# A change to a kernel

A Trainium2 kernel in raw Bass. Each change is traced through the code before it is run; then its result is given, and at the end why.

## The inputs

From the reference program:

~~~python
D_MODEL = 1024
BATCH = 1
SEQ = 256
DEPTH = 1
GDN_HEADS = 8
GDN_DK = 128
GDN_DV = 128
GDN_CONV = 4
GDN_CHUNK = 64
DIL_PATTERN = ((128, 1), (512, 4), (2048, 16))
DIL_HEADS_PER_GROUP = 4
DIL_HD = 128
DIL_BLOCK = 128
N_EXPERTS = 64
TOP_K = 8
N_GROUPS = 8
TOPK_GROUPS = 4
D_EXPERT = 256
D_SHARED = 256
ROUTE_SCALE = 2.5
MOE_TOKEN_BLOCK = 512
EPS = 1e-6
GDN_QK_W = GDN_HEADS * GDN_DK
GDN_V_W = GDN_HEADS * GDN_DV
N_DIL_GROUPS = len(DIL_PATTERN)
DIL_HEADS = N_DIL_GROUPS * DIL_HEADS_PER_GROUP
DIL_W = DIL_HEADS * DIL_HD
DIL_OUT_W = DIL_HEADS_PER_GROUP * DIL_HD
SPLIT_WIDTHS = (GDN_QK_W, GDN_QK_W, GDN_V_W, GDN_V_W, GDN_HEADS, GDN_HEADS,
                DIL_W, DIL_W, DIL_W, D_MODEL, D_MODEL)
IN_W = sum(SPLIT_WIDTHS)
SPLIT_OFFSETS = tuple(sum(SPLIT_WIDTHS[:i + 1]) for i in range(len(SPLIT_WIDTHS) - 1))
DEPTH_2 = 2
N_MIXERS = 2
N_META = 16
N_HEADS = 8
HEAD_DIM = D_MODEL // (2 * N_HEADS)
V_DIM = 2 * HEAD_DIM
CONV_WIDTH = 3
CONV_GROUPS = 8
def setup_inputs(seed=0):
    out = dict(first_inputs(seed))
    for name, value in second_inputs(seed + 1).items():
        if name != "x":
            out[name + "_2"] = value
    return out
def setup_inputs(seed=0):
    import zlib
    import numpy as np
    out = dict(_drawn_inputs(seed))
    spreads = {}
    factors = {'dil_q_norm_g': 3.562, 'dil_k_norm_g': 3.084}
    for name, (base, spread) in spreads.items():
        noise = np.random.default_rng([zlib.crc32(name.encode()), seed]).standard_normal(out[name].shape)
        drawn = base * np.exp(spread * noise) if base else spread * noise
        out[name] = __import__('jax').numpy.asarray(drawn.astype(out[name].dtype))
    for name, factor in factors.items():
        out[name] = (out[name] * factor).astype(out[name].dtype)
    return out
~~~

## The kernel

This version passes the check below. Parts that the changes do not touch are left out, as marked.

~~~python
from contextlib import ExitStack
import concourse.bass as bass
import numpy as np
from concourse import mybir
ALU = mybir.AluOpType
ACT = mybir.ActivationFunctionType
AX = mybir.AxisListType
F32 = mybir.dt.float32
F32R = mybir.dt.float32r
P = 128
D = 1024
KB = 8
# ... lines 13 to 37 left out
LEVELS = [1, 2, 4, 8, 16, 32, 64]
# ... lines 39 to 88 left out
KEYS_AT = {SLOTS.index((p, 1)): p for p in range(4)}
# ... lines 90 to 118 left out
PLAN = stream_plan()
AT = {key: n for n, key in enumerate(PLAN)}
# ... lines 121 to 124 left out
    at, before, count, held, touched, dense = {}, {}, [0] * RAW, [None] * RAW, list(range(-RAW, 0)), ("w_eg", "w_eu", "w_ed")
# ... lines 126 to 156 left out
STATS = [("x", T, "ADPADPAD"), ("r1", T, "ADPADPAD"), ("r2", L, "AAAAAAAA"), ("m0", LATE, "ADPADPDA"), ("a0", LATE, "AAAAAAAA"),
         ("d0", LATE, "ADPADPAD"), ("b0", LATE, "AAAAAAAA"), ("m1", T, "ADPADPDA"), ("a1", T, "AAAAAAAA"), ("d1", T, "ADPADPAD")]
SI = {s[0]: i for i, s in enumerate(STATS)}
def square_counts():
    at, out = {"A": 0, "D": 0, "P": 0}, {}
# ... lines 162 to 215 left out
LV = LEVELS[1:]
def event_tables():
# ... lines 218 to 256 left out
    for d in range(2):
        lists[f"delta{d}_pe"] = [(x, r) for r in range(2) for x in
                                 ["kk", "gb", "qk", "atb", ("tb", 0), ("tb", 1)]
                                 + [y for s in LV for y in [("p1", s)] + ([("p2", s)] if s < 64 else []) + [("p3", s)]]
                                 + [(n, m) for n in ("u0", "S1", "r1", "u1", "bo", "rsum", "spr") for m in range(2)]]
        lists[f"delta{d}_act"] = [(x, r) for r in range(2) for x in
                                  ["eA", "eD", "eX", "AT"] + [("PB", s) for s in LV] + ["NF"]
                                  + [(n, m) for n in ("u0", "S1", "u1", "sq", "std", "yh") for m in range(2)]]
        lists[f"delta{d}_dve"] = [(x, r) for r in range(2) for x in
                                  ["X", "D0", "kkA", "Ab", "QK", "N", "M0", ("V", 0), ("V", 1)]
                                  + [y for s in LV for y in ([("M", s)] if s < 64 else []) + [("N", s)]]
                                  + [(n, m) for n in ("r1", "f", "g1") for m in range(2)]]
        lists[f"delta{d}_pool"] = [(x, r) for r in range(2) for x in
                                   ["A0", ("UO", 2), ("qd", 0), ("qd", 1)] + [("UO", s) for s in LV[1:-1]]
# ... lines 271 to 290 left out
    lists.update(att_pe=pe, att_act=act, att_dve=dve, att_pool=pool)
# ... lines 292 to 310 left out
        self.e, self.S, self.own, self.n, self.seen, self.made = e, S, own, 0, {}, {}
    def wait_ge(self, name, value):
        if name in EVT:
            value = EVT[name][value]
        if self.seen.get(name, 0) < value:
            self.e.wait_ge(self.S[name], value)
            self.seen[name] = value
    def then_inc(self, ins, name, event=None):
        self.made[name] = self.made.get(name, 0) + 1
        if event is not None:
            want = EVT[name][event] if name in EVT else event
            assert want == self.made[name], (name, event, want, self.made[name])
        ins.then_inc(self.S[name], 1)
# ... lines 324 to 329 left out
def program(nc, ins, out):
# ... lines 331 to 333 left out
    with ctx:
# ... lines 335 to 338 left out
        S = {}
# ... lines 340 to 395 left out
        WS = [{n: sb(f"g{n}{s}", 512, scope=sg).rearrange("p (m j) -> p m j", m=4)
               for n in ("A", "AT", "M", "N", "D2", "X")} for s in range(2)]
# ... lines 398 to 443 left out
        index = sb("index", 2, mybir.dt.uint32, sx)
# ... lines 445 to 462 left out
        sx.close()
        s2 = ExitStack()
        MT = sb("MT", KB * L, scope=s2).rearrange("p (b t) -> p b t", b=KB)
        MF = [sb(f"mf{i}", L, scope=s2) for i in range(3)]
        OT = tuple(a.rearrange("p (b t) -> p b t", b=KB) for a in YR)
        sa = ExitStack()
        lam_ = sb("lam", 256, scope=sa)
        lamp = sb("lamp", 128, scope=sa)
        QK2 = sb("QK2", 16 * L, scope=sa).rearrange("p (b t) -> p b t", b=16)
        VV = sb("VV", 3072, scope=sa).rearrange("p (t n) -> p t n", t=3)
        PP = [sb(f"pp{i}", 832, scope=sa).rearrange("p (c k) -> p c k", c=2) for i in range(2)]
        PA = [sb(f"at{i}", 644, scope=sa) for i in range(2)]
        OF = [sb(f"of{i}", LATE, scope=sa) for i in range(2)]
        OS = [sb(f"os{i}", LATE, scope=sa) for i in range(2)]
        TW = sb("tw", 64, scope=sa).rearrange("p (d c k) -> p d c k", d=2, c=2)
        C2, nc2 = columns(CONST["c2"])
        c2_t = sb("kc2", nc2, scope=sa)
        sa.close()
        sc_ = ExitStack()
        X2 = tuple(a.rearrange("p (b t) -> p b t", b=32) for a in sbr("X", 32 * L, sc_))
        sc_.close()
        sv_ = ExitStack()
        BCU = sb("BCU", 24 * L, scope=sv_).rearrange("p (b t) -> p b t", b=24)
        YV = [sb(f"yv{i}", L, scope=sv_) for i in range(2)]
        sv_.close()
        s2.close()
        def cg(n):
            o, w = CG[n]
            return cg_t[:, o:o + w]
        def cd(n):
            o, w = CD[n]
            return cd_t[:, o:o + w]
        def c2(n):
            o, w = C2[n]
            return c2_t[:, o:o + w]
        def ck(n, rows=P):
            o, w = CK[n]
            return ck_t[0:rows, o:o + w]
        def f32(ap):
            return ap.bitcast(F32)
        def bc4(x):
            return x.unsqueeze(1).to_broadcast([P, 4, P])
        def b4(bank):
            return bank.rearrange("p (m j) -> p m j", m=4)
        def m2(x):
# ... lines 508 to 513 stand in the diff
            k = LV.index(s) % 2
            return X["A"].rearrange("p m j -> p (m j)")[:, 256 * k:256 * k + 256].rearrange("p (m j) -> p m j", m=4)
        def bs4(x, rows=P):
            return x.unsqueeze(1).to_broadcast([rows, 4, 64])
        HALVES = [slice(0, 64), slice(64, P)]
        beta, gg, gc, egc, nbeg, kdf, tmp16 = (gb[:, 16 * i:16 * i + 16].rearrange("p (t h) -> p t h", t=2) for i in range(7))
        ea = gb[:, 112:120]
        conv = sm("conv").rearrange("p (b j) -> p b j", b=24)
        cv2 = sm("conv2").rearrange("p (b j) -> p b j", b=8)
        n2 = sm("norm2").rearrange("p (i k) -> p i k", i=8)
        MATS = [(m, i) for m in range(2) for i in range(2)]
        X0 = slice(META, L)
        ALLT = slice(0, L)
        XL = slice(L - LATE, L)
        LAYER = [(XL, LATE), (X0, T)]
        SCOL = {"x": X0, "r1": X0, "d1": X0}
        SBANK = {"x": 7, "r1": 2, "r2": 3, "m0": 4, "a0": 5, "d0": 4, "b0": 5, "m1": 4, "a1": 5, "d1": 4}
        DENSE = [NE] + list(range(NDENSE))
        def gather_bank(q, n):
            return ps[(0 if q else 1) + 2 * (n % 2)]
        def place_bank(q):
            return ps[2 if q else 0]
        def region(k):
            return ps[4 + k // 2][:, (k % 2) * T:(k % 2 + 1) * T]
        FIRST2 = [2, 4, 5, 6]
        def half_raw(u):
            key = SPLIT[u // 2]
            slot, landed = PLACE[key]
            return slot, landed, raw[slot][:, (u % 2) * 1024:(u % 2 + 1) * 1024]
        def raw_of(key):
            if key in EARLY:
                return f"sraw{EARLY[key]}", 16, early[EARLY[key]]
            slot, landed = PLACE[key]
            return f"raw{slot}", landed, raw[slot]
        def piece(q, n):
            i = 3 * q + n
            return f"lane{i % 2}", 16 * LANES * (i // 2 + 1), BUF[i % 2]
        def finished(i):
            q, n = divmod(i, 3)
            return (("gt", q, 1), ("up", q, 1), ("dn", q, 1, 1))[n]
        def ada_bank(i):
            return ps[(3, 6, 5)[i % 3] if i < 8 else 3][:, 0:T]
        def blk(u, k, w=P, o=0):
            c = (u % NS) * 1024 + o + k * w
            return tuple(x[:, c:c + w] for x in WHL)
        def blk2(u, k):
            c = (u % NS) * 1024
            return tuple(x[:, c:c + 2048].rearrange("p (m k n) -> p k m n", m=2, k=KB)[:, k] for x in WHL)
        def sync_engine(e):
            w = Eng(e, S, "act")
            def of_place(name, p):
                w.wait_ge("rt_dve", "num")
                return ins[name][e.value_load(num[0:1, p:p + 1], min_val=0, max_val=NE - 1)]
# ... lines 567 to 575 left out
            def load_paired(key):
                i, j = divmod(PAIRED[key], LANES)
                w.wait_ge("rt_pe", "cs")
                if i == 1:
                    for other in BEFORE["piece"]:
                        free_ring(other)
# ... lines 582 to 601 left out
            e.dma_start(sm_t, ins["small"]).then_inc(S["sm"], 16)
            e.dma_start(cn_t, ins["cn"]).then_inc(S["cn"], 16)
            e.dma_start(R, ins["x"]).then_inc(S["x"], 16)
            for m in range(len(PLAN)):
                load(m)
                if m == AT["w_in", 0]:
                    e.dma_start(wba, ins["w_ba"]).then_inc(S["wba"], 16)
                if m == AT["w_in", 1]:
                    e.dma_start(cg_t, ins["cg"]).then_inc(S["cg"], 16)
                if m == AT["w_in", 22]:
# ... lines 612 to 616 left out
                if m == AT["w_out", 3]:
# ... lines 618 to 621 left out
                if m == AT["w_in2", 1]:
# ... lines 623 to 633 left out
        def tensor_engine(e):
            w = Eng(e, S, "act")
            def mm(o, a, b, start=True, stop=True, skip=False):
                return e.matmul(o, a, b, start=start, stop=stop, skip_group_check=skip)
# ... lines 638 to 681 left out
            def keep_pace(bank, n):
                for _ in range(n):
                    mm(ps[bank][:, 0:T], ones, cn_t[:, 0:T])
# ... lines 685 to 803 left out
            def delta(p):
                d, r = p % 2, p // 2
                pe, act, dve, pool = (f"delta{d}_{n}" for n in ("pe", "act", "dve", "pool"))
                b0, b1 = ps[4 + 2 * d], ps[5 + 2 * d]
                B, X = Q[p], WS[d]
                hw = HW[d]
                def col(x, n):
                    return x[:, n * P:(n + 1) * P]
                def q_(m, i):
                    return B[:, m, i * P:(i + 1) * P]
                def k_(m, i):
                    return B[:, 2 + m, i * P:(i + 1) * P]
                def v_(m, i):
                    return B[:, 4 + m, i * P:(i + 1) * P]
                w.wait_ge("nrm_dve", ("qn", p, 1))
                if r:
                    w.wait_ge(dve, (("g1", 1), r - 1))
                elif d == 0:
                    w.wait_ge("nrm_dve", ("qn", 1, 1))
                else:
                    w.wait_ge("dec_dve", "kd0")
                for n, (m, i) in enumerate(MATS):
                    t = mm(col(b0, n), k_(m, i), k_(m, i))
                w.then_inc(t, pe, ("kk", r))
                w.wait_ge("dec_dve", "g")
                for n, (m, i) in enumerate(MATS):
                    t = mm(col(b1, n), gg[:, i, 2 * p + m:2 * p + m + 1].to_broadcast([P, P]), cn("tri"))
                w.then_inc(t, pe, ("gb", r))
                yield
                yield
                w.wait_ge(dve, ("kkA", r))
                w.wait_ge("nrm_dve", ("qn", p, 0))
                for n, (m, i) in enumerate(MATS):
                    t = mm(col(b0, n), k_(m, i), q_(m, i))
                w.then_inc(t, pe, ("qk", r))
                yield
                w.wait_ge(dve, ("Ab", r))
                w.wait_ge(act, ("eX", r))
                for n in range(4):
                    t = tr(col(b1, n), X["A"][:, n, :])
                w.then_inc(t, pe, ("atb", r))
                yield
                w.wait_ge("sil_act", ("sil", p, 2))
                for m, tb, sem, ev in ((0, b0, dve, "QK"), (1, b1, act, "AT")):
                    w.wait_ge(sem, (ev, r))
                    tr(tb[:, 0:P], v_(m, 0))
                    tr(tb[:, P:2 * P], v_(m, 1))
                    w.then_inc(tr(tb[:, 2 * P:3 * P], k_(m, 0)), pe, (("tb", m), r))
                yield
                for s in LV:
                    if s == 2:
# ... lines 855 to 872 stand in the diff
                                t = mm(halved(b1)[h, n, :], small(X["N"])[h, n, :], small(X["X"])[h, n, :])
                        w.then_inc(t, pe, (("p2", s), r))
                        for n in range(4):
                            for h in HALVES:
                                t = mm(halved(b0)[h, n, :], small(X["X"])[h, n, :], small(X["N"])[h, n, :])
                    else:
                        for n in range(4):
                            t = mm(halved(b0)[0:64, n, :], small(X["X"])[64:P, n, :], small(X["N"])[64:P, n, :])
                    w.then_inc(t, pe, (("p3", s), r))
                    yield
                bk = (b0, b1)
                for m in range(2):
                    w.wait_ge(dve, (("N", 64), r))
                    w.wait_ge(act, ("NF", r))
                    w.then_inc(mm(bk[m][:, 0:P], X["A"][:, 2 * m, :], hw[m]["vb0"]), pe, (("u0", m), r))
                yield
                for m in range(2):
                    w.wait_ge(act, (("u0", m), r))
                    w.then_inc(mm(bk[m][:, 0:P], hw[m]["kd"], hw[m]["u0"]), pe, (("S1", m), r))
                yield
                for m in range(2):
                    w.wait_ge(act, (("S1", m), r))
                    w.then_inc(mm(bk[m][:, 0:P], k_(m, 1), hw[m]["S1"]), pe, (("r1", m), r))
                yield
                for m in range(2):
                    w.wait_ge(dve, (("r1", m), r))
                    w.then_inc(mm(bk[m][:, 0:P], X["A"][:, 2 * m + 1, :], hw[m]["vb0"]), pe, (("u1", m), r))
                yield
                for m in range(2):
                    w.wait_ge(act, (("u1", m), r))
                    w.wait_ge(pool, (("qd", m), r))
                    mm(bk[m][:, 0:P], hw[m]["u0"], X["D2"][:, 2 * m, :])
                    mm(bk[m][:, P:2 * P], hw[m]["S1"], hw[m]["qd"], True, False)
                    w.then_inc(mm(bk[m][:, P:2 * P], hw[m]["u1"], X["D2"][:, 2 * m + 1, :], False, True), pe, (("bo", m), r))
                yield
                for m in range(2):
                    s_ = X["M"].rearrange("p (h m) j -> p h (m j)", h=2)[:, m, :]
                    w.wait_ge(act, (("sq", m), r))
                    for c in range(2):
                        t = mm(bk[m][:, c:c + 1], s_[:, c * P:(c + 1) * P], ones[:, 0:1])
                    w.then_inc(t, pe, (("rsum", m), r))
                yield
                for m in range(2):
                    w.wait_ge(act, (("std", m), r))
                    for c in range(2):
                        t = mm(bk[m][:, c * P:(c + 1) * P], SV[4 + 2 * d + m][:, c:c + 1].to_broadcast([P, P]), ident)
                    w.then_inc(t, pe, (("spr", m), r))
                yield
            def project_dil(o):
                def lengths(i):
                    bk = ps[2 + i % 2]
                    w.wait_ge("dil_pool", ("sq", i))
                    if i >= 2:
                        w.wait_ge("dil_dve", ("qn", i - 2))
                    else:
                        w.wait_ge("mod", 24)
                    w.then_inc(mm(bk, ones, SQW[i % 2]), "dil_pe", ("sum", i))
# ... lines 930 to 1542 left out
            def conv_in():
                us = [HALF["w_in2", 12 + 4 * j + p] + m for p in range(4) for j in range(3) for m in range(2)]
                three(us[:3], [free2("c", 0, b)[:, 0:LATE] for b in range(3)], HI["conv"], XL)
                for b in range(3, 24):
                    bk = free2("c", 0, b)
                    w.then_inc(proj(us[b], bk[:, 0:LATE], HI["conv"], 0, 8, XL), "used", USED[us[b]])
                    if b == 3:
                        for k in range(KB):
                            sum_squares("b0", k)
# ... lines 1552 to 1581 left out
        def scalar_engine(e):
# ... lines 1583 to 1600 left out
            def copy(o, i):
                return act(o, i, ACT.Copy)
            def split(v):
# ... lines 1604 to 1609 left out
                w.then_inc(copy(WHL[0][:, (v % NS) * 1024:(v % NS + 1) * 1024], x), "wh", v + 1)
# ... lines 1611 to 1625 left out
            def to_h(inst, c, ks=range(KB), shift=None):
                n = L - META if c is X0 else L
                for k in ks:
                    q = 8 * inst + k
                    w.wait_ge("hx", q + 1)
                    if shift is None:
                        t = copy(H[0][:, k, c], TF[q % 3][:, 0:n])
# ... lines 1633 to 1646 left out
            def ada_rows(n):
# ... lines 1648 to 1651 left out
                w.then_inc(copy(AE[i % 2], ada_bank(i)), "adaE", MULTIPLIED[n] + 1)
# ... lines 1653 to 1700 left out
                    if n:
                        smooth(n - 1)
                    yield
                if b == NSLOT1:
                    taps(b - 1)
            def decays():
                w.wait_ge("dec_pe", "ba")
                w.then_inc(copy(bat[0:16, :], ps[7][0:16, 0:T]), "dec_act", "bat")
                yield
                yield
                ba = ps[6][:, 0:32].rearrange("p (t c) -> p t c", t=2)
                w.then_inc(act(ea, sm("a_log"), ACT.Exp), "dec_act", "ea")
                w.wait_ge("dec_pe", "baT")
                w.then_inc(act(beta, ba[:, :, 0:8], ACT.Exp, scale=-1.0), "dec_act", "e1")
                w.wait_ge("dec_dve", "gg0")
                w.chain(act(tmp16, gg, ACT.Abs))
                w.settle()
                w.chain(act(tmp16, tmp16, ACT.Exp, scale=-1.0))
                w.settle()
                w.then_inc(act(tmp16, tmp16, ACT.Ln, bias=1.0), "dec_act", "ln")
                yield
                yield
                w.wait_ge("dec_dve", "kd0")
                w.then_inc(act(kdf[:, 0, :], kdf[:, 0, :], ACT.Exp), "dec_act", "kdf")
                w.then_inc(act(egc, gc, ACT.Exp), "dec_act", "egc")
                yield
            def delta(p):
                d, r = p % 2, p // 2
                pe, me, dve, pool = (f"delta{d}_{n}" for n in ("pe", "act", "dve", "pool"))
                bk = (ps[4 + 2 * d], ps[5 + 2 * d])
                X, hw = WS[d], HW[d]
                yield
                w.wait_ge(pool, ("A0", r))
                w.then_inc(act(X["A"], X["A"], ACT.Exp, scale=-1.0), me, ("eA", r))
                w.wait_ge(dve, ("D0", r))
                w.then_inc(act(X["D2"], X["D2"], ACT.Exp), me, ("eD", r))
                w.then_inc(act(X["X"], b4(bk[1]), ACT.Exp), me, ("eX", r))
                yield
                yield
                w.wait_ge(pe, ("atb", r))
                w.chain(copy(X["AT"][0:64], b4(bk[1])[0:64]))
                w.then_inc(copy(X["AT"][64:P, :, 0:64], b4(bk[1])[64:P, :, 64:P]), me, ("AT", r))
                yield
                yield
                for s in LV:
                    w.wait_ge(pe, (("p1", s), r))
# ... lines 1747 to 1754 stand in the diff
                    yield
                    yield
                for n in ("u0", "S1", None, "u1"):
                    for m in range(2):
                        if n:
                            w.wait_ge(pe, ((n, m), r))
                            w.then_inc(copy(hw[m][n], bk[m][:, 0:P]), me, ((n, m), r))
                    yield
                for m in range(2):
                    w.wait_ge(dve, (("f", m), r))
                    s_ = X["M"].rearrange("p (h m) j -> p h (m j)", h=2)[:, m, :]
                    w.then_inc(act(s_, bk[m][:, 0:T].rearrange("p (h j) -> p h j", h=2), ACT.Square), me, (("sq", m), r))
                yield
                for m in range(2):
                    w.wait_ge(pe, (("rsum", m), r))
                    w.then_inc(inverse_root(SV[4 + 2 * d + m][:, 0:2], bk[m][:, 0:2], bias=eps, scale=1.0 / P), me, (("std", m), r))
                yield
                for m in range(2):
                    f = X["A"].rearrange("p (h m) j -> p h (m j)", h=2)[:, m, :]
                    w.wait_ge(dve, (("g1", m), r))
                    w.then_inc(copy(YH[0][:, 2 * p + m, :], f), me, (("yh", m), r))
                yield
            def project_set(o):
                def std(i):
                    w.wait_ge("dil_pe", ("sum", i))
                    w.then_inc(inverse_root(ps[2 + i % 2], ps[2 + i % 2], bias=eps, scale=1.0 / P), "dil_act", ("std", i))
                for j in range(6):
                    i = 6 * o + j
                    u = HALF["w_in", 16 + o + 2 * j]
                    advance(u)
                    yield
                    yield
                    advance(u + 1)
                    yield
                    if j:
                        std(i - 1)
                    yield
                for n in (o, o + 2, o + 4):
                    key = ("w_in", 28 + n)
                    u = HALF[key]
                    advance(u)
                    for d in range(2):
                        w.wait_ge(f"delta{d}_pool", (("yl", 1), 1))
                    w.wait_ge("used", USED[u])
                    w.then_inc(copy(VD[:, :, n * 256:(n + 1) * 256], ps[EV[key][0] % 2].rearrange("p (t n) -> p t n", t=2)), "evA", EV[key][2])
                    if n == o:
# ... lines 1801 to 1803 left out
            def dil_attention(s):
# ... lines 1805 to 1808 left out
                for i in range(2):
# ... lines 1810 to 1813 left out
                    for q in range(i + 1):
                        w.wait_ge(pe, (("tr", i, q), r))
                        j0, j1 = 512 * q, min(n, 512 * q + 512)
                        w.then_inc(copy(PT[d][:, j0:j1], (y, x)[q][:, 0:j1 - j0]), me, (("pt", i, q), r))
                    yield
                    w.wait_ge(pe, (("pv", i), r))
                    w.then_inc(copy(YB[0][:, s, i * P:(i + 1) * P], (x, y)[i][:, 0:P]), me, (("yh", i), r))
# ... lines 1821 to 1830 left out
            def up_dil():
                h = HALF["w_up_dil", 0]
                advance(h)
                for n in range(4):
# ... lines 1835 to 1837 left out
                    w.then_inc(copy(YH[0][:, 2 * n:2 * n + 2, :], GB[:, 2 * n:2 * n + 2, :]), "mgh", n + 1)
            def w_out():
                for u in range(4):
# ... lines 1841 to 1844 left out
                    if u == 2:
                        w.wait_ge("wr", 16)
                        w.then_inc(copy(wr_[0], wrr), "wrh", 1)
                    if u == 3:
                        log_exp()
                    for k in (2 * u, 2 * u + 1):
                        if STATS[SI["r1"]][2][k] == "A":
                            w.wait_ge(*EV["w_out", u][1:])
                            square("r1", k, R[:, k, X0])
            def moe():
# ... lines 1855 to 1860 left out
                def high(i):
# ... lines 1862 to 1864 left out
                    w.then_inc(copy(AR[0], AF), "moe_act", ("ah", i))
                def gathered(q, n):
# ... lines 1867 to 1869 left out
                    w.then_inc(copy(HG[:, 2 * n:2 * n + 2, :], m2(gather_bank(q, n))), "quad_act", ("gp", q, n))
# ... lines 1871 to 1873 left out
                def second(q, n, at):
                    x = piece(q, n)[2]
                    w.wait_ge("quad_pe", (("gt", q, 0), ("up", q, 0), ("dn", q, 0, 1))[n])
                    w.then_inc(copy(x[:, 2 * 2048:3 * 2048], x[:, bass.ds(at, 2048)]), "quad_act", ("cp", q, n))
# ... lines 1878 to 1882 left out
                def spread(q):
# ... lines 1884 to 1886 left out
                    w.then_inc(copy(CWB, place_bank(q)[:, T:2 * T]), "quad_act", ("cb", q))
                def turned(q, r):
# ... lines 1889 to 1891 left out
                    w.then_inc(copy(ATP[r], m2(ps[1 + 2 * r][:, 0:T])), "quad_act", ("at", q, r))
                def rows(q, r, m):
# ... lines 1894 to 1896 left out
                    w.then_inc(copy(YP[r][0][:, m * 512:(m + 1) * 512], ps[1 + 2 * m]), "quad_act", ("yh", q, r, m))
# ... lines 1898 to 1900 left out
                w.then_inc(copy(CT[0:64, :], ps[3][0:64, 0:T]), "rt_act", "lc")
# ... lines 1902 to 1907 left out
                def by_token(n):
# ... lines 1909 to 1911 left out
                    w.then_inc(copy(HT[part][:, c:c + 512], ps[4 + n % 4]), "rt_act", ("ht", n))
# ... lines 1913 to 1915 left out
                w.then_inc(copy(CT[0:64, :], ps[3][0:64, 256:512]), "rt_act", "cT")
# ... lines 1917 to 2018 left out
            def turned(r, d):
# ... lines 2020 to 2023 left out
                w.chain(copy(PA[d][:, 0:256], x[:, 0:256]))
                w.then_inc(copy(PA[d][:, 256:640], y[:, 0:384]), "att_act", ("pt", r, d))
            def turned_few(r):
# ... lines 2027 to 2029 left out
                w.then_inc(copy(PA[0][0:16, 640:644], ps[6][0:16, 0:4]), "att_act", ("qt", r))
            def high_heads(r, d):
                w.wait_ge("att_dve", ("on", r, d))
                w.then_inc(copy(OT[0][:, 2 * r + d, XL], OF[d]), "att_act", ("oh", r, d))
            def empty(r, d):
# ... lines 2035 to 2037 left out
                w.then_inc(copy(OF[d][:, 2:LATE], ps[4 + d][:, 0:T]), "att_act", ("f", r, d))
                w.wait_ge("att_pe", ("tv", r, d))
                w.then_inc(copy(OF[d][:, 0:2], ps[3 + 4 * d][:, 0:2]), "att_act", ("ft", r, d))
# ... lines 2041 to 2080 left out
            def empty2(kind, layer, b, o, n):
                i, sem, v = EV2[kind, layer, b]
                if sem == "e2_act":
                    w.then_inc(copy(o, ps[RING[i % len(RING)]][:, 0:n]), sem, v)
            def squares2(name, k, src):
                if STATS[SI[name]][2][k] == "A":
# ... lines 2087 to 2091 left out
            def mixer_out(layer):
                name = f"m{layer}"
                c, n = LAYER[layer]
                for u in range(4):
                    for m in range(2):
# ... lines 2097 to 2103 left out
                        if b < 7 and STATS[SI[name]][2][b] == "A":
# ... lines 2105 to 2108 left out
            def mlp(layer):
# ... lines 2110 to 2117 left out
                def high(b):
                    w.wait_ge("sqr", 32 * layer + b + 1)
                    w.then_inc(copy(X2[0][:, b, c], MF[(32 * layer + b) % 3][:, 0:n]), "xh", 32 * layer + b + 1)
# ... lines 2121 to 2127 left out
                for g in range(4):
# ... lines 2129 to 2132 left out
                    for m in range(2):
# ... lines 2134 to 2137 left out
                        if STATS[SI[name]][2][k] == "A":
# ... lines 2139 to 2141 left out
            def conv_in():
# ... lines 2143 to 2146 left out
                def high(k):
                    w.wait_ge("cvz", k + 1)
                    w.then_inc(copy(OT[0][:, k, X0], YV[k % 2][:, X0]), "cvh", k + 1)
                for b in range(1, 4):
                    advance(us[b])
                mean_square("b0", XL)
# ... lines 2153 to 2165 left out
            w.then_inc(copy(csz.rearrange("p (k n) -> p k n", k=KB)[:, :, 0], csl), "cs", 1)
            w.wait_ge("x", 16)
            for k in range(KB):
                if STATS[0][2][k] == "A":
# ... lines 2170 to 2188 left out
            w.then_inc(copy(wb_[0], wba), "cs", 2)
# ... lines 2190 to 2220 left out
        def vector_engine(e):
            w = Eng(e, S, "dve")
            def tt(o, a, b, op):
                return e.tensor_tensor(o, a, b, op)
            def ts(o, a, s, op):
                return e.tensor_scalar(o, a, s, None, op)
            def stt(o, a, s, b, op0, op1):
                return e.scalar_tensor_tensor(out=o, in0=a, scalar=s, in1=b, op0=op0, op1=op1)
            def split(v):
# ... lines 2230 to 2234 left out
                w.then_inc(tt(WHL[1][:, c], x, f32(WHL[0][:, c]), ALU.subtract), "wl", v + 1)
# ... lines 2236 to 2248 left out
            def to_h(inst, name, c, gcol, shift=None, ks=range(KB), x=None):
# ... lines 2250 to 2252 left out
                def low(k):
                    q = 8 * inst + k
                    w.wait_ge("hh", q + 1)
                    w.then_inc(stt(H[1][:, k, c], TF[q % 3][:, 0:n], shift(k), f32(H[0][:, k, c]), ALU.add, ALU.subtract), *HLV[inst, k])
# ... lines 2257 to 2268 left out
            def weigh_rows(n, k0, k1):
# ... lines 2270 to 2279 left out
                for k in range(k0, k1):
                    if k == 0:
                        t = ts(o, x[:, 0], csl[:, 0:1], ALU.mult)
# ... lines 2283 to 2293 left out
            def low_of(inst, k, c, gcol):
                w.wait_ge("hh", 8 * inst + k + 1)
                w.then_inc(stt(H[1][:, k, c], R[:, k, c], gcol(k), f32(H[0][:, k, c]), ALU.mult, ALU.subtract), *HLV[inst, k])
# ... lines 2297 to 2342 left out
            def decays():
# ... lines 2344 to 2348 left out
                w.chain(ts(beta, beta, 1.0, ALU.add))
# ... lines 2350 to 2360 left out
                w.then_inc(tt(kdf[:, 0, :], ps[7][:, 16:24], gc[:, 0, :], ALU.subtract), "dec_dve", "kd0")
# ... lines 2362 to 2365 left out
            def delta(p):
                d, r = p % 2, p // 2
                pe, act, me, pool = (f"delta{d}_{n}" for n in ("pe", "act", "dve", "pool"))
                b0, b1 = ps[4 + 2 * d], ps[5 + 2 * d]
                X, hw = WS[d], HW[d]
                yield
                w.wait_ge(pe, ("gb", r))
                w.wait_ge("dec_dve", "nbeg")
                if r:
                    w.wait_ge(act, (("yh", 1), r - 1))
                for n, (m, i) in enumerate(MATS):
                    h = 2 * p + m
                    t = ts(X["X"][:, n, :], b1[:, n * P:(n + 1) * P], gc[:, i, h:h + 1], ALU.subtract)
                    if n < 3:
                        w.chain(t)
                w.then_inc(t, me, ("X", r))
                w.wait_ge("cg", 16)
                w.wait_ge(me, ("X", r))
                w.settle()
                w.then_inc(tt(X["D2"], X["X"], bc4(cg("pm2")), ALU.subtract), me, ("D0", r))
                w.wait_ge(act, ("eA", r))
                w.wait_ge(pe, ("kk", r))
                w.then_inc(tt(X["A"], b4(b0), X["A"], ALU.mult), me, ("kkA", r))
                w.wait_ge(me, ("kkA", r))
                for n, (m, i) in enumerate(MATS):
                    h = 2 * p + m
                    t = ts(X["A"][:, n, :], X["A"][:, n, :], beta[:, i, h:h + 1], ALU.mult)
                    if n < 3:
                        w.chain(t)
                w.then_inc(t, me, ("Ab", r))
                yield
                w.wait_ge(pe, ("qk", r))
                w.wait_ge(act, ("eD", r))
                w.then_inc(tt(X["D2"], b4(b0), X["D2"], ALU.mult), me, ("QK", r))
                yield
                w.wait_ge(act, ("AT", r))
                w.chain(tt(small(X["N"]), X["AT"][:, :, 0:64], bs4(cg("up1")), ALU.mult))
                w.settle()
                w.then_inc(tt(small(X["N"]), bs4(cg("eye")), small(X["N"]), ALU.subtract), me, ("N", r))
                for h in HALVES:
                    w.chain(tt(small(X["M"])[h], X["A"][h, :, h], bs4(cg("lo1")[h], 64), ALU.mult))
                w.settle()
                w.then_inc(tt(small(X["M"]), bs4(cg("eye")), small(X["M"]), ALU.subtract), me, ("M0", r))
                yield
                for m in range(2):
                    h = 2 * p + m
                    tb = (b0, b1)[m]
                    w.wait_ge(pe, (("tb", m), r))
                    w.wait_ge("dec_act", "kdf")
                    w.chain(ts(hw[m]["vb0"], tb[:, 0:P], beta[:, 0, h:h + 1], ALU.mult))
                    w.chain(ts(hw[m]["vb1"], tb[:, P:2 * P], beta[:, 1, h:h + 1], ALU.mult))
                    w.then_inc(ts(hw[m]["kd"], tb[:, 2 * P:3 * P], kdf[:, 0, h:h + 1], ALU.mult), me, (("V", m), r))
                yield
                for s in LV:
                    yield
                    if s < 64:
                        w.wait_ge(pe, (("p2", s), r))
                        w.then_inc(tt(small(X["M"]), small(X["M"]), halved(b1), ALU.subtract), me, (("M", s), r))
                    w.wait_ge(pe, (("p3", s), r))
                    if s < 64:
                        t = tt(small(X["N"]), small(X["N"]), halved(b0), ALU.subtract)
                    else:
                        t = ts(X["A"][0:64, :, 64:P], halved(b0)[0:64], -1.0, ALU.mult)
                    w.then_inc(t, me, (("N", s), r))
                    yield
                yield
                yield
                for m in range(2):
                    w.wait_ge(pe, (("r1", m), r))
                    w.settle()
                    w.then_inc(stt(hw[m]["vb0"], (b0, b1)[m][:, 0:P], nbeg[:, 1, 2 * p + m:2 * p + m + 1], hw[m]["vb1"], ALU.mult, ALU.add),
                               me, (("r1", m), r))
                yield
                yield
                fs = [X["A"].rearrange("p (h m) j -> p h (m j)", h=2)[:, m, :] for m in range(2)]
                for m in range(2):
                    w.wait_ge(pe, (("bo", m), r))
                    w.wait_ge(*EV["w_in", 12 + p][1:])
                    w.then_inc(stt(fs[m], (b0, b1)[m][:, 0:T], sm("gdn_g"), Q[p][:, 6 + m, :], ALU.mult, ALU.mult), me, (("f", m), r))
                yield
                yield
                for m in range(2):
                    w.wait_ge(pe, (("spr", m), r))
                    w.then_inc(tt(fs[m], fs[m], (b0, b1)[m][:, 0:T], ALU.mult), me, (("g1", m), r))
                yield
            def project_set(o):
                def norm(i, u):
                    ys = QD[:, 2 * u:2 * u + 2, :]
                    w.wait_ge("dil_act", ("std", i))
                    w.then_inc(stt(ys, ys, sm("dq_g" if u < 6 else "dk_g"), m2(ps[2 + i % 2]), ALU.mult, ALU.mult), "dil_dve", ("qn", i))
                for j in range(6):
                    i = 6 * o + j
                    n = o + 2 * j
                    key = ("w_in", 16 + n)
                    u = HALF[key]
                    advance(u)
                    yield
                    if j > 1:
                        norm(i - 2, n - 4)
                    yield
                    advance(u + 1)
                    yield
                    for d in range(2):
                        w.wait_ge(f"delta{d}_pool", (("yl", 1), 1))
                    w.wait_ge("used", USED[u + 1])
                    w.then_inc(e.tensor_copy(QD[:, 2 * n:2 * n + 2, :], m2(ps[EV[key][0] % 2])), "evD", EV[key][2])
                    yield
                for n in (o, o + 2, o + 4):
                    u = HALF["w_in", 28 + n]
                    advance(u)
                    if n == o:
                        norm(6 * o + 4, o + 8)
# ... lines 2478 to 2481 left out
            def dil_attention(s):
# ... lines 2483 to 2487 left out
                for i in range(2):
# ... lines 2489 to 2500 left out
                    w.then_inc(ts(sv[:, 1:2], sv[:, 0:1], -1.0, ALU.mult), me, (("nm", i), r))
# ... lines 2502 to 2504 left out
                    w.then_inc(ts(pb[:, 0:n], pb[:, 0:n], sv[:, 3:4], ALU.mult), me, (("pw", i), r))
# ... lines 2506 to 2508 left out
                    w.then_inc(tt(YB[1][:, s, i * P:(i + 1) * P], (x, y)[i][:, 0:P], f32(YB[0][:, s, i * P:(i + 1) * P]), ALU.subtract),
# ... lines 2510 to 2558 left out
            def route():
# ... lines 2560 to 2580 left out
                do(ts(gm, gm, -BIG, ALU.is_equal))
# ... lines 2582 to 2600 left out
                w.then_inc(ts(sel, sel, 2 * BIG, ALU.is_equal), "rt_dve", "sel")
# ... lines 2602 to 2615 left out
            def order_experts():
# ... lines 2617 to 2621 left out
                w.chain(ts(above, nrow[0:64, :], ncol, ALU.is_gt))
# ... lines 2623 to 2625 left out
                w.then_inc(ts(perm, ck("order", 64), place, ALU.is_equal), "rt_dve", "perm")
# ... lines 2627 to 2631 left out
            def chosen():
                w.wait_ge("rt_dve", "cs")
                w.then_inc(ts(mks, cms[:, :, NDENSE:NE], 0.0, ALU.is_gt), "rt_dve", "mk")
            def place_tokens():
# ... lines 2636 to 2647 left out
                w.chain(ts(has, cnt[:, 1:4], float(CAP), ALU.is_gt))
                do(ts(a3, cnt[:, 0], 3.0 * CAP, ALU.is_gt))
                w.chain(e.tensor_scalar(no, has, -1.0, 1.0, ALU.mult, ALU.add))
                w.chain(e.tensor_scalar(na3, a3, -1.0, 1.0, ALU.mult, ALU.add))
                do(tt(bc, has[:, 0], has[:, 1], ALU.subtract))
                do(tt(back, bc, na3, ALU.mult))
                w.chain(tt(fore, no[:, 2], back, ALU.subtract))
                do(stt(part, has[:, 2], 3.0, back, ALU.mult, ALU.add))
                sv = src.rearrange("p (q n) -> p n q", n=3)
                w.chain(ts(sv[:, 0], has[:, 0], 2048.0, ALU.mult))
                w.chain(ts(sv[:, 1], has[:, 1], 4096.0, ALU.mult))
                w.then_inc(ts(sv[:, 2], part, 2048.0, ALU.mult), "rt_dve", "src")
# ... lines 2660 to 2662 left out
                do(ts(off[:, 1], off[:, 1], float(CAP), ALU.add))
                do(stt(off[:, 2], bc, -float(CAP), off[:, 1], ALU.mult, ALU.add))
                do(ts(off[:, 2], off[:, 2], float(CAP), ALU.add))
# ... lines 2666 to 2678 left out
                w.chain(ts(sid[:, :, 0, :], VQ[:, 0, 0:2, :], -1.0, ALU.add))
                sid2 = sid[:, :, 1, :].rearrange("p t (q j) -> p j t q", j=LANES)
                w.chain(ts(sid2[:, 0], two[:, 0, 0:2], -1.0 - CAP, ALU.add))
                for m in range(3):
                    w.chain(tt(sid2[:, m + 1], two[:, m + 1, 0:2], off[:, m].unsqueeze(1).to_broadcast([P, 2, NQUAD]), ALU.subtract))
# ... lines 2684 to 2686 left out
                for r in range(2):
                    t = tt(CW[:, :, r, 1, :], VQ[:, r, 2:4, :], f32(CW[:, :, r, 0, :]), ALU.subtract)
# ... lines 2689 to 2691 left out
            def moe():
# ... lines 2693 to 2727 left out
                def indexed(q):
# ... lines 2729 to 2733 left out
                    w.then_inc(e.tensor_scalar(index, x, -1.0, 0.0, ALU.add, ALU.max), "quad_dve", ("ix", q))
                def matched(q):
# ... lines 2736 to 2738 left out
                    for r in range(2):
                        t = ts(ST[r], ck("token"), tk[:, r:r + 1], ALU.is_equal)
# ... lines 2741 to 2752 left out
                def rows(q, r, m):
# ... lines 2754 to 2757 left out
                    w.then_inc(tt(YP[r][1][:, c], ps[1 + 2 * m], f32(YP[r][0][:, c]), ALU.subtract), "quad_dve", ("yl", q, r, m))
# ... lines 2759 to 2834 left out
            def values(p, i):
# ... lines 2836 to 2841 left out
                w.then_inc(ts(VV[0:nq, i, p * 256:(p + 1) * 256], bk[0:nq, 0:256], SV[8][0:nq, i:i + 1], ALU.mult), "ph_dve", 7 * p + 5 + i)
            def project_first():
# ... lines 2844 to 2863 left out
                w.chain(tt(lm[:, 2:3], lm[:, 1:2], lm[:, 0:1], ALU.subtract))
                w.chain(e.memset(SV[6][:, 4:8], EPS))
                w.settle()
                w.chain(ts(lm[:, 3:4], sm("subln"), 1.0 - LAM0, ALU.mult))
                w.then_inc(ts(lm[:, 2:3], lm[:, 2:3], -LAM0, ALU.add), "lam_dve", "lam")
# ... lines 2869 to 2889 left out
            def largest(r, d):
# ... lines 2891 to 2904 left out
                w.then_inc(ts(sv[:, 4:8], sv[:, 0:4], -1.0, ALU.mult), "att_dve", ("m", r, d))
            def few():
                return TW[0:2].rearrange("p d c k -> p (d c) k"), lambda x: x.unsqueeze(2).to_broadcast([2, 4, 16])
            def largest_few(r):
# ... lines 2909 to 2912 left out
                w.then_inc(tt(t4, t4, wide(SV[9][0:2, 0:4]), ALU.subtract), "att_dve", ("tm", r))
            def weights_few(r):
# ... lines 2915 to 2923 left out
                w.chain(ts(ro, ro, lm[0:2, 2:3], ALU.mult))
# ... lines 2925 to 2973 left out
            def attend_last():
# ... lines 2975 to 2990 left out
                for d in range(2):
                    w.wait_ge("att_act", ("oh", 3, d))
                    w.settle()
                    w.then_inc(tt(OT[1][:, 6 + d, XL], OF[d], f32(OT[0][:, 6 + d, XL]), ALU.subtract), "att_dve", ("ol", 3, d))
# ... lines 2995 to 3089 left out
            def conv_in():
# ... lines 3091 to 3093 left out
                x = rstd("b0")
                done = 0
                def conv3(k):
# ... lines 3097 to 3100 left out
                    w.chain(ts(y_[:, X0], u_[:, X0], cv2[:, k, 2:3], ALU.mult))
# ... lines 3102 to 3117 left out
                norms("b0")
# ... lines 3119 to 3122 left out
            def scales(q):
# ... lines 3124 to 3127 left out
                w.chain(ts(g, mod[:, 8 + 2 * q:10 + 2 * q], 1.0, ALU.add))
# ... lines 3129 to 3164 left out
            w.chain(ts(s2g, mod[:, 32:40], 1.0, ALU.add))
# ... lines 3166 to 3182 left out
        def gpsimd_engine(e):
            w = Eng(e, S, "pool")
            def tt(o, a, b, op):
                return e.tensor_tensor(o, a, b, op)
# ... lines 3187 to 3194 left out
            def delta(p):
# ... lines 3196 to 3203 left out
                w.then_inc(tt(X["A"], X["X"], bc4(cg("pm1")), ALU.add), me, ("A0", r))
                yield
                yield
                w.wait_ge(act, ("AT", r))
                w.wait_ge(dve, ("M0", r))
                w.then_inc(tt(masked(X, 2), X["AT"][:, :, 0:64], bs4(cg("up2")), ALU.mult), me, (("UO", 2), r))
# ... lines 3210 to 3213 left out
                w.then_inc(tt(masked(X, 4), X["AT"][:, :, 0:64], bs4(cg("up4")), ALU.mult), me, (("UO", 4), r))
                yield
                for s in LV:
                    if s < 16:
                        w.wait_ge(pe, (("p1", s), r))
                        w.then_inc(tt(masked(X, 4 * s), X["AT"][:, :, 0:64], bs4(cg(f"up{4 * s}")), ALU.mult), me, (("UO", 4 * s), r))
# ... lines 3220 to 3223 left out
                fs = [X["A"].rearrange("p (h m) j -> p h (m j)", h=2)[:, m, :] for m in range(2)]
                yield
                yield
                for m in range(2):
                    h = 2 * p + m
                    w.wait_ge(act, (("yh", m), r))
                    w.then_inc(tt(YH[1][:, h, :], fs[m], f32(YH[0][:, h, :]), ALU.subtract), me, (("yl", m), r))
# ... lines 3231 to 3245 left out
            def moe():
                def low(i):
# ... lines 3248 to 3250 left out
                    w.then_inc(tt(AR[1], AF, f32(AR[0]), ALU.subtract), "moe_pool", ("al", i))
# ... lines 3252 to 3268 left out
                def fetch_rows(q):
# ... lines 3270 to 3273 left out
                    for r in range(2):
                        at = bass.IndirectOffsetOnAxis(ap=index[:, r:r + 1], axis=0)
# ... lines 3276 to 3285 left out
            def attend(r):
                if r:
                    for d in range(2):
                        w.wait_ge("att_act", ("oh", r - 1, d))
                        w.then_inc(tt(OT[1][:, 2 * r - 2 + d, XL], OF[d], f32(OT[0][:, 2 * r - 2 + d, XL]), ALU.subtract), "att_pool", ("ol", r - 1, d))
# ... lines 3291 to 3301 left out
            def mlp(layer):
                c, n = LAYER[layer]
                for b in range(32):
                    w.wait_ge("xh", 32 * layer + b + 1)
                    w.then_inc(tt(X2[1][:, b, c], MF[(32 * layer + b) % 3][:, 0:n], f32(X2[0][:, b, c]), ALU.subtract), "xl", 32 * layer + b + 1)
# ... lines 3307 to 3310 left out
            def conv_in():
# ... lines 3312 to 3320 left out
                def low(k):
                    w.wait_ge("cvh", k + 1)
                    w.then_inc(tt(OT[1][:, k, X0], YV[k % 2][:, X0], f32(OT[0][:, k, X0]), ALU.subtract), "cvl", k + 1)
# ... lines 3324 to 3336 left out
            w.then_inc(tt(wb_[1], wba, f32(wb_[0]), ALU.subtract), "low", 1)
# ... lines 3338 to 3341 left out
            for n in range(4):
                w.wait_ge("mgh", n + 1)
                w.then_inc(tt(YH[1][:, 2 * n:2 * n + 2, :], GB[:, 2 * n:2 * n + 2, :], f32(YH[0][:, 2 * n:2 * n + 2, :]), ALU.subtract), "mgl", n + 1)
# ... lines 3345 to 3349 left out
            w.then_inc(tt(wr_[1], wrr, f32(wr_[0]), ALU.subtract), "low", 2)
# ... lines 3351 to 3383 left out
def tile_weights(w):
    K, N = w.shape
    return halves(np.moveaxis(w.reshape(K, N // 256, 256), 1, 0))
# ... lines 3387 to 3389 left out
def kernel(**inputs):
# ... lines 3391 to 3397 left out
    small = {
# ... lines 3399 to 3415 left out
    arrays = {
        "x": x.T.reshape(8, P, L).transpose(1, 0, 2),
        "small": np.concatenate([small[n] for n, _ in SMALL], axis=1),
# ... lines 3419 to 3444 left out
~~~

## The check

Each version is built for the chip and then run in the instruction-level simulator with its race detector on. The run must end, and the outputs must be finite and agree with the reference within bounds. A version can fail by a data race, a semaphore race, a deadlock, NaN or inf, wrong values, a read of memory that it has not written, or a refusal by the build. The simulator fills memory that was never written with NaN and refuses most reads of bytes that still belong to an earlier tile. The race detector takes semaphore waits and drains, with what follows from them, as order. Queue order serves between TensorE's matmuls and transposes, except in the row-tile case below; on another engine it does not order a compute instruction's write after an earlier compute instruction's read, whatever the distance. It also counts as data races, when nothing orders them, two engines on one PSUM bank and 32-partition quadrant, reads included; two matmuls from different row tiles of one tiling mode into one bank and quadrant; and two Pool instructions in which different Q7 cores both read or both write the same 16 partitions, the cores being counted from each operand's start partition. A wait on an engine's compute instruction covers its earlier compute instructions. Most reads of SBUF or PSUM bytes last written under another tensor's name are refused, padding included.

## Change 1, to the kernel above

~~~diff
--- before.py
+++ after.py
@@ -508,6 +508,8 @@
             return x.rearrange("p (m t) -> p m t", m=2)
         def halved(bank):
             return bank[:, 0:256].rearrange("p (m j) -> p m j", m=4)
+        def other(bank):
+            return bank[:, 256:512].rearrange("p (m j) -> p m j", m=4)
         def small(x):
             return halved(x.rearrange("p m j -> p (m j)"))
         def masked(X, s):
@@ -855,18 +857,20 @@
                         w.wait_ge(dve, (("V", 1), r))
                         w.wait_ge(dve, ("M0", r))
                     else:
-                        w.wait_ge(dve, (("N", s // 2), r))
+                        w.wait_ge(dve, (("M", s // 2), r))
                     if s < 64:
                         w.wait_ge(pool, (("UO", s), r))
                         for n in range(4):
                             for h in HALVES:
-                                t = mm(halved(b0)[h, n, :], masked(X, s)[h, n, :], small(X["M"])[h, n, :])
+                                t = mm(other(b0)[h, n, :], masked(X, s)[h, n, :], small(X["M"])[h, n, :])
                     else:
                         for n in range(4):
-                            t = mm(halved(b0)[64:P, n, :], X["AT"][0:64, n, 64:P], small(X["M"])[0:64, n, :])
+                            t = mm(other(b0)[64:P, n, :], X["AT"][0:64, n, 64:P], small(X["M"])[0:64, n, :])
                     w.then_inc(t, pe, (("p1", s), r))
                     yield
                     w.wait_ge(act, (("PB", s), r))
+                    if s > 2:
+                        w.wait_ge(dve, (("N", s // 2), r))
                     if s < 64:
                         for n in range(4):
                             for h in HALVES:
@@ -1747,8 +1751,9 @@
                     if s == 2:
                         w.wait_ge(pool, (("qd", 1), r))
                     h = slice(0 if s < 64 else 64, P)
-                    w.then_inc(copy(small(X["X"])[h], halved(bk[0])[h]), me, (("PB", s), r))
+                    w.then_inc(copy(small(X["X"])[h], other(bk[0])[h]), me, (("PB", s), r))
                     if s == 64:
+                        w.wait_ge(dve, (("N", 32), r))
                         w.chain(copy(X["A"][64:P, :, 0:64], bs4(ident[64:P, 0:64], 64)))
                         w.chain(copy(X["A"][0:64, :, 0:64], small(X["N"])[0:64]))
                         w.then_inc(copy(X["A"][64:P, :, 64:P], small(X["N"])[64:P]), me, ("NF", r))
~~~

### Trace

1. Hunks, in order.
   - `other(bank)` is new: columns 256:512 of a bank, viewed as [128, 4, 64].
   - PE, `delta`, top of a level with s > 2: the wait on `("N", s // 2)` becomes `("M", s // 2)`.
   - PE: the p1 products move from `halved(b0)` to `other(b0)`, in both the s < 64 and the s = 64 branch.
   - PE: after the `("PB", s)` wait, a wait on `("N", s // 2)` is added for s > 2.
   - ACT: the PB copy reads `other(bk[0])`, and a wait on `("N", 32)` precedes the `X["A"]` copies at s = 64.

2. Is `other(b0)` legal? A bank holds 512 fp32, as `gather_bank` and `b4(bank)` uses show, and columns 256:512 end at 2048 bytes. The reader and the writer use the same view, so PB reads what p1 wrote. Each matmul writes 64 columns inside one bank. The shape matches `small(X["X"])`. This closes.

3. Do the new event names exist, and can the waits be met? The dve list has `([("M", s)] if s < 64 else [])`, so M 2 to 32 exist, and p1 asks for M 2 (s = 4) to M 32 (s = 64). N 32 exists too. DVE produces N(s/2) after waiting for `("p3", s // 2)`, which PE issued in the previous level, before p1(s). ACT's wait for N(32) at s = 64 therefore rests on p3(32), already issued. There is no cycle.

4. Do the SBUF operands remain ordered? p1(4) reads M after M(2). `X["X"]` is rewritten by PB(4) after p1(4), and PE queue order puts p3(2), its last reader, before p1(4); a wait on an engine's compute instruction covers its earlier compute instructions. p2(4) reads `X["N"]` after the new N(2) wait. At s = 64 the NF copies read `X["N"]` after N(32). `masked(X, 16)` is rewritten by Pool after p1(4), and that half of `X["A"]` was read by p1(4) itself. These close.

5. What about PSUM bank b0, now that p1 does not wait for N? DVE at s = 2 runs
   `w.wait_ge(pe, (("p2", s), r))`, increments M(2), then `w.wait_ge(pe, (("p3", s), r))` and `t = tt(small(X["N"]), small(X["N"]), halved(b0), ALU.subtract)`, which reads b0, all 128 partitions, columns 0:256.
   PE after p3(2) reaches s = 4: it waits for M(2), incremented before N(2) is issued, and for `("UO", 4)`. Then it writes `other(b0)`: columns 256:512 of the same bank, the same partitions.

6. Could something else order N(2) before p1(4)? The printed Pool line makes UO 4 before its level loop, after AT and M0, with no N. M(2) covers only what DVE did earlier, and N(2) comes later. PE's own seen waits reach M0 and V before the level. The added N(2) wait stands after p1(4). In the other direction, DVE's N(2) waits only for p3(2), which precedes p1(4). So the DVE read and the PE write are unordered both ways. The Trainium skill's PSUM page says that collisions go by bank and quadrant, disjoint columns included, so the split into halves gives no separation.

7. Does ACT meet the same bank? PB(4) waits for p1(4) and reads `other(bk[0])`, while DVE's N(2) may still read `halved(b0)`. ACT and DVE reads of one bank and quadrant count too. The same holds at middle trips: s = 16 has p1(16) waiting for M(8), while N(8) reads b0.

8. Is the last trip different? p3(32) has h = 64:128 as rows and outputs partitions 64:128 of b0. p1(64) takes `X["AT"][0:64, ...]` into `other(b0)[64:P, ...]`: another row tile, same bank and quadrants. Earlier the N(32) wait, resting on p3(32), stood between them. M(32) rests only on p2(32), so nothing now waits for p3(32). Queue order does not serve across row tiles of one tiling mode in one bank and quadrant, which gives a second race.

9. Does `first_mm` in p1 harm the half that N still reads? The skill's PSUM page says it clears bits, not data, and every p1, p2 and p3 product is a single start-and-stop matmul. Values would hold apart from the collision.

10. Weighing: no deadlock, missing event or stale operand was found. The unordered pair p1(4) write against N(2) read on bank b0 exists on the first pair of levels, and it recurs at later levels; the row-tile pair at s = 64 comes later. The forecast is a data race reported as a PSUM bank conflict.

Verdict before the run: it fails with a data race (chance of passing: 4 in 100).

### Result

The version failed with a data race.

~~~text
PsumBankConflict: PSUM bank conflict (core 0): PE WRITE(ps4) and the earlier DVE READ(ps4) both use PSUM bank 4, partitions 0-31, and nothing orders them: the earlier instruction is DVE instruction #182 and engine PE is only synchronized with DVE instructions through #181.
Prior Instruction I-17907 : DVE TensorTensor wait:S[s_delta0_pe]>=9 out=[dt.float32@gN0_set:[[512, 128], [1, 256]]] in=[dt.float32@gN0_set:[[512, 128], [1, 256]], dt.float32@ps4_set:[[512, 128], [1, 256]]] op=AluOpType.subtract  update:S[s_delta0_dve]++1
Current Instruction I-932 :  PE Matmult wait:S[s_delta0_pool]>=5 out=[dt.float32@ps4_set+256:[[512, 64], [1, 64]]] in=[dt.float32@gM0_set:[[512, 64], [1, 64]], dt.float32@gA0_set+256:[[512, 64], [1, 64]]] start_tensor_calc=True stop_tensor_calc=True tile_size=(64, 64) tile_position=(0, 0) 
~~~

## Trying a fix

Steps 5 and 6 already found this fault. DVE instruction #182, which reads ps4, is N(2) on halved(b0). The PE Matmult is p1(4) at ps4+256, ordered only through #181, M(2). Steps 7 and 8 add the ACT and row-tile pairs. Since M frees b1, p1 and PB belong there.

~~~diff
--- before.py
+++ after.py
@@ -863,8 +863,8 @@
                         for n in range(4):
                             for h in HALVES:
-                                t = mm(other(b0)[h, n, :], masked(X, s)[h, n, :], small(X["M"])[h, n, :])
+                                t = mm(other(b1)[h, n, :], masked(X, s)[h, n, :], small(X["M"])[h, n, :])
                     else:
                         for n in range(4):
-                            t = mm(other(b0)[64:P, n, :], X["AT"][0:64, n, 64:P], small(X["M"])[0:64, n, :])
+                            t = mm(other(b1)[64:P, n, :], X["AT"][0:64, n, 64:P], small(X["M"])[0:64, n, :])
                     w.then_inc(t, pe, (("p1", s), r))
                     yield
@@ -1752,5 +1752,5 @@
                         w.wait_ge(pool, (("qd", 1), r))
                     h = slice(0 if s < 64 else 64, P)
-                    w.then_inc(copy(small(X["X"])[h], other(bk[0])[h]), me, (("PB", s), r))
+                    w.then_inc(copy(small(X["X"])[h], other(bk[1])[h]), me, (("PB", s), r))
                     if s == 64:
                         w.wait_ge(dve, (("N", 32), r))
~~~

M(s // 2) ends the DVE read of b1 before p1 writes it, PB ends the ACT read before p2, and N(s // 2) guards b0 before p3. At s = 64, M(32) rests on p2(32) and N(32) on p3(32), so both row-tile changes are ordered. At s = 2, V(1) and AT free b1. No count or space changes. The remaining risk is an access of b1 in left-out lines, which seems small. Chance of passing: 91 in 100.

The patched version passed the check.

The run confirms the prediction: the version passes, though the patched version was not run on a chip. The patch cures the fault. p1 and PB use b1, whose last VectorE read M(s // 2) ends, while N(s // 2) may still read b0. The overlap that the change wanted stays, and no wait is added. The passing run took the three edits together, so none is proven alone. The printed lines show no further place to mend.

## Why change 1 failed

The check's rule of one bank and 32-partition quadrant decides, and the Trainium skill's PSUM page says the same of disjoint columns. Before the change, the `("N", s // 2)` wait stood before p1 and ordered the VectorE read of b0 ahead of the next write there.

A chip is exposed too: where the two accesses overlap in time, that page measures a TensorE write against a VectorE read of one bank and quadrant as an error, with mostly wrong read data.

The trace in hindsight. The forecast was right, and steps 5 and 6 decided it. Step 5's "incremented before N(2) is issued" is unsupported: no printed line makes N(2) wait for M(2), and the race does not need it. Step 6 speaks for Pool with the lines just before the UO 4 line left out; "only synchronized with DVE instructions through #181" settles that doubt.

Step 8's "nothing now waits for p3(32)" is too broad: N(32) still waits for p3(32), but no printed wait before p1(64) rests on it.

Step 7's PB(4) against N(2) and step 8's p3(32) against p1(64) were not shown by a run of their own. The patched version has neither: PB(4) reads b1 while N(2) reads b0, and p1(64) goes to b1 while p3(32) is in b0. There the M(32) wait covers p2(32), b1's previous writer.

To carry over. When a wait is moved behind a matmul so that it may run beside another engine's read or write of PSUM, check that the two use different banks or 32-partition quadrants; other columns of one bank do not separate them. Check also what the moved wait ordered between different row tiles.
